# A change to a kernel

A Trainium2 kernel in raw Bass. Each change is traced through the code before it is run; then its result is given, and at the end why.

## The inputs

From the reference program:

~~~python
D_MODEL = 1024
BATCH = 1
SEQ = 512
DEPTH = 2
D_MLSTM = D_MODEL
N_MLSTM_HEADS = 4
MLSTM_HEAD_DIM = D_MLSTM // N_MLSTM_HEADS
D_CONV = D_MODEL
N_CONV_GROUPS = 8
D_MIX = D_MLSTM + D_CONV
D_IN_PROJ = 2 * D_MLSTM + 2 * D_CONV
MLSTM_CONV_K = 4
CONFORMER_CONV_K = 31
CHUNK = 128
D_FF = 4 * D_MODEL
N_ADA = 6
EPS = 1e-6
DEPTH_2 = 1
HEAD_DIM = 64
A_HEADS = 8
A_KV_HEADS = 2
IDX_HEADS = 8
IDX_DIM = 64
TOPK_MAX = 256
B_HEADS = 8
B_KV_HEADS = 2
WINDOW = 128
Q_BLOCK = 128
D_FF_2 = 4 * D_MODEL
ROPE_THETA = 10000.0
RMS_EPS = 1e-6
LN_EPS = 1e-6
A_Q = A_HEADS * HEAD_DIM
A_KV = A_KV_HEADS * HEAD_DIM
IDX_Q = IDX_HEADS * IDX_DIM
B_Q = B_HEADS * HEAD_DIM
B_KV = B_KV_HEADS * HEAD_DIM
SPLIT_SIZES = (A_Q, A_KV, A_KV, IDX_Q, IDX_DIM, IDX_HEADS, B_Q, B_KV, B_KV, D_MODEL, D_MODEL)
D_IN = sum(SPLIT_SIZES)
_drawn_inputs = setup_inputs
def setup_inputs(seed=0):
    out = dict(first_inputs(seed))
    for name, value in second_inputs(seed + 1).items():
        if name != "x":
            out[name + "_2"] = value
    return out
def setup_inputs(seed=0):
    import zlib
    import numpy as np
    out = dict(_drawn_inputs(seed))
    spreads = {}
    factors = {'b_conv_m': 4.332,
     'g_mh': 3.299,
     'b_dw': 3.629,
     'b_cn': 6.398,
     'attn_norm_w_2': 5.682,
     'idx_k_norm_w_2': 8.0,
     'idx_k_norm_b_2': 8.0,
     'sinks_2': 33.28,
     'mlp_norm_w_2': 3.331,
     'final_norm_w_2': 8.011}
    for name, (base, spread) in spreads.items():
        noise = np.random.default_rng([zlib.crc32(name.encode()), seed]).standard_normal(out[name].shape)
        drawn = base * np.exp(spread * noise) if base else spread * noise
        out[name] = __import__('jax').numpy.asarray(drawn.astype(out[name].dtype))
    for name, factor in factors.items():
        out[name] = (out[name] * factor).astype(out[name].dtype)
    return out
~~~

## The kernel

This version passes the check below. Parts that the changes do not touch are left out, as marked.

~~~python
from contextlib import ExitStack
import numpy as np
import concourse.bass as bass
from concourse import mybir
ALU = mybir.AluOpType
ACT = mybir.ActivationFunctionType
F32 = mybir.dt.float32
F32R = mybir.dt.float32r
P = 128
T = 512
D = 1024
NT = D // P
# ... lines 13 to 28 left out
I_GLU, I_XM, I_V, I_Q, I_K, I_GATE, I_Z, I_OUT, I_FF = 0, 16, 24, 26, 28, 30, 32, 40, 56
# ... lines 30 to 36 left out
V_BADA, V_GPREM, V_GPOSTM, V_GPREF, V_GPOSTF, V_BCM, V_GMH, V_BDW, V_GCN, V_BCN = 0, 48, 56, 64, 72, 80, 88, 96, 104, 112
V_WCM, V_WDW = 128, 160
PARAM_DMAS = 15
class Signal:
    def __init__(self, sem, layer=0, group=0):
        self.sem, self.layer, self.group = sem, layer, group
# ... lines 43 to 52 left out
class Steps:
    def __init__(self, eng, sem):
        self.eng, self.sem, self.n, self.loops, self.began = eng, sem, 0, [], []
    def did(self, instruction):
        instruction.then_inc(self.sem, 1)
        self.n += 1
        return self.n
    def wait(self, n=None):
        v = self.n if n is None else n
        for register, per in self.loops:
            v = register * per + v
        self.eng.wait_ge(self.sem, v)
# ... lines 65 to 67 left out
    def leave(self, times):
        _, per = self.loops.pop()
# ... lines 70 to 127 left out
LAYER = layer_plan()
# ... lines 129 to 135 left out
J_OUT = J_BRANCH + 8
J_FF = J_OUT + 8
# ... lines 138 to 167 left out
SECOND = second_plan()
USED_FIRST = 2 * RING
def program(nc, w, out):
    ctx = ExitStack()
    with ctx:
# ... lines 173 to 176 left out
        def sem(name):
            return ctx.enter_context(nc.semaphore(name))
# ... lines 179 to 200 left out
        ident = sb("ident", [P, P])
        ones = sb("ones", [P, P])
        upper = sb("upper", [P, P])
        cols = sb("cols", [P, T])
# ... lines 205 to 210 left out
        scale = sb("scale", [P, 4 * NT])
        shift = sb("shift", [P, 2 * NT])
# ... lines 213 to 225 left out
        PM = [ps(f"side{i}") for i in range(4)]
# ... lines 227 to 242 left out
        one_row = ones[0:HEADS, 0:1].to_broadcast([HEADS, T])
# ... lines 244 to 281 left out
        done = Signal(sem("product_done"), LAYER.used[-1], 2 * FF_CHUNKS)
# ... lines 283 to 290 left out
        cols_done = Signal(sem("param_columns_done"), 1)
        ada_loaded = [Signal(sem(f"ada_loaded{b}"), 0, 16 * ADA_GROUP) for b in range(2)]
        ada_used = Signal(sem("ada_used"), 0, ADA_GROUP)
# ... lines 294 to 300 stand in the diff
        x_ready = Signal(sem("x_ready"), 16)
        hv_ready = Signal(sem("h_value_ready"), 16)
        hh_ready = Signal(sem("h_high_ready"), 16)
# ... lines 304 to 396 left out
        dve_sem = sem("vector_steps")
# ... lines 398 to 406 left out
        def square(m, t):
            return tile(SH if m == 1 else SF, t)
        def wait(eng, place, signal, n):
            eng.wait_ge(signal.sem, place.value(signal, n))
# ... lines 411 to 427 left out
        def _(sp):
# ... lines 429 to 431 left out
            def load(plan, i, src, dst=None):
# ... lines 433 to 435 left out
                sp.dma_start(slot if dst is None else dst(slot), src).then_inc(loaded[chunk_slot(i)].sem, 16)
# ... lines 437 to 466 left out
            for l in range(LAYERS):
# ... lines 468 to 471 left out
                def param(dst, src):
                    sp.dma_start(dst, src).then_inc(params_loaded.sem, 16)
# ... lines 474 to 484 left out
                for p in range(4):
                    load_pair(LAYER, I_GLU + 4 * p, w_in, 0, 3 * D + p * CW)
                    load_pair(LAYER, I_GLU + 4 * p + 2, w_in, 0, 2 * D + p * CW, load_params if p == 0 else None)
                    if l == 0:
                        load_ada(l, unit_cols(ADA_FIRST + p), ADA_FIRST + p)
                for p in range(4):
                    load_pair(LAYER, I_XM + 2 * p, w_in, 0, p * CW)
                for i0, name in ((I_V, "w_v"), (I_Q, "w_q"), (I_K, "w_k")):
                    for c in range(2):
                        load(LAYER, i0 + c, w[name][l, 2 * c:2 * c + 2].rearrange("h (k p) e -> p (h k) e", p=P))
                for c, (r0, r1) in enumerate(((0, 2048), (2048, 3072))):
                    n = (r1 - r0) // T
                    load(LAYER, I_GATE + c,
                         w["w_gates"][l, r0:r1, :].rearrange("(a p h) g -> p a (h g)", p=P, h=HEADS),
                         lambda slot: gate_weights(slot, n))
                for p in range(4):
                    load_pair(LAYER, I_Z + 2 * p, w_in, 0, D + p * CW)
                def w_out(r, c):
                    return w["w_out"][l, r:r + KC * P, c:c + CW]
                for p in range(4):
                    load_pair(LAYER, I_OUT + 2 * p, w_out, D, p * CW)
                for p in range(4):
                    load_pair(LAYER, I_OUT + 8 + 2 * p, w_out, 0, p * CW)
# ... lines 508 to 511 left out
                with sp.Fori(0, FF) as g:
                    place = Place(l, g)
                    load_group(LAYER, I_FF,
# ... lines 515 to 523 left out
            for p, (col, n) in enumerate(PROJ):
                if n == CW:
                    load_pair(SECOND, 2 * p, w_in_2(n), 0, col)
                else:
                    for kh in range(2):
                        load(SECOND, 2 * p + kh, rows_of(w_in_2(n)(kh * KC * P, col)), lambda slot: slot[:, :, 0:n])
# ... lines 530 to 540 left out
            for p in range(4):
                for b, name in enumerate(("w_branch_a_2", "w_branch_b_2")):
                    load(SECOND, J_BRANCH + 2 * p + b, rows_of(w[name][0, :, p * CW:(p + 1) * CW]))
            for p in range(4):
                load_pair(SECOND, J_OUT + 2 * p, lambda r, c: w["w_out_2"][0, r:r + KC * P, c:c + CW], 0, p * CW)
            with sp.Fori(0, FF) as g:
                place = Place(LAYERS, g)
                load_group(SECOND, J_FF,
# ... lines 549 to 557 left out
        def _(pool):
            pool.memset(ones[:], 1.0).then_inc(pool_sem, 1)
            pool.memset(ident[:], 0.0).then_inc(pool_sem, 1)
# ... lines 561 to 565 left out
            pool.affine_select(out=ident[:], in_=ident[:], compare_op=ALU.not_equal, fill=1.0, base=0,
# ... lines 567 to 576 left out
            def low_part(place, plan, i):
                if i in plan.plain:
                    return
                n = plan.width.get(i, CW)
                s = chunk_slot(i)
# ... lines 582 to 592 stand in the diff
                    self.added = 0
                def add(self, place, n):
                    for u in range(self.added, min(self.added + n, TAPS)):
                        t = SHARED + u % SHARES
# ... lines 597 to 599 left out
                            wait(pool, place, tap_used, u + 1 - SHARES)
                        wait(pool, place, tap_ready, u + 1)
                        pool.tensor_tensor(tile(SC, t), tile(SC, t), tap[u % 4], ALU.add).then_inc(tap_used.sem, 1)
                    self.added = min(self.added + n, TAPS)
# ... lines 604 to 610 stand in the diff
                taps.add(place, 12)
                for i in range(I_Z, I_OUT + AHEAD):
                    low_part(place, LAYER, i)
                    taps.add(place, 4)
                for hd in range(HEADS):
                    low_part(place, LAYER, I_OUT + AHEAD + hd)
                    wait(pool, place, sqn_ready, 2 * hd + 2)
                    pool.tensor_tensor(head_square(2 * hd), head_square(2 * hd), head_square(2 * hd + 1),
# ... lines 619 to 644 stand in the diff
            def high_part(place, plan, i):
                if i in plan.plain:
                    return
# ... lines 648 to 651 left out
            class Ahead:
                def __init__(self, plan, made):
                    self.plan, self.made = plan, made
                def of(self, place, i, last=None):
                    upto = i + AHEAD + 1
                    if last is not None:
# ... lines 658 to 664 left out
            def deviation(place, sums, n, signal):
                act.activation(root[:, 0:sums.shape[1]], sums, ACT.Sqrt, bias=eps_col,
                               scale=1.0 / n).then_inc(signal.sem, 1)
            def norm_stats(place, m, src, ready):
                for t in range(NT):
                    ready(t)
                    act.activation(square(m, t), src(t), ACT.Square).then_inc(sq_ready.sem, 1)
# ... lines 672 to 674 left out
            def split_high(place, n, move=None):
                for t in range(NT):
                    wait(act, place, hv_ready, 8 * n + t + 1)
                    if move is not None:
# ... lines 679 to 682 left out
            def mlp_group(place, plan, ahead, i0, o0, sums=None, last=None):
# ... lines 684 to 692 left out
                if sums is None:
# ... lines 694 to 706 left out
            class Taps:
                def __init__(self):
                    self.made = 0
                def first(self, place):
                    for t in range(SHARED, NT):
                        wait_taken(act, place, o_glua(t))
                        act.activation(tile(SC, t), gated(t, 0, T), ACT.Identity, bias=cols[:, V_BDW + t:V_BDW + t + 1],
                                       scale=cols[:, V_WDW + t:V_WDW + t + 1]).then_inc(tap_first.sem, 1)
                def make(self, place, n):
                    for u in range(self.made, min(self.made + n, TAPS)):
# ... lines 717 to 720 left out
                        act.activation(tap[u % 4], gated(t, k, T), ACT.Identity,
                                       scale=cols[:, at:at + 1]).then_inc(tap_ready.sem, 1)
# ... lines 723 to 726 left out
            for i in range(AHEAD):
                high_part(Place(), LAYER, i)
            for l in range(LAYERS):
                place = Place(l)
                ahead = Ahead(LAYER, AHEAD)
                norm_stats(place, 0, lambda t: X[:, t, :], lambda t: wait(act, place, x_ready, t + 1))
                split_high(place, 0, lambda t: shift[:, t:t + 1])
                for p in range(4):
                    for t in (2 * p, 2 * p + 1):
                        ahead.of(place, I_GLU + 4 * p + t % 2)
                        wait_done(act, place, LAYER, o_glub(t))
# ... lines 738 to 740 left out
                def silu_short(t):
                    wait(act, place, c4_ready, t + 1)
                    act.activation(tile(SF, t), tile(SF, t), ACT.Silu,
                                   bias=cols[:, V_BCM + t:V_BCM + t + 1]).then_inc(xc_ready.sem, 1)
                taps = Taps()
                wait(act, place, ada_summed, 1 + (ADA_GLU if l == 0 else 2 * ADA_UNITS))
                for t in range(NT):
                    o = O_XM + t
                    ahead.of(place, I_XM + t)
                    wait_done(act, place, LAYER, o)
# ... lines 751 to 757 left out
                for hd in range(HEADS):
                    for t in (2 * hd, 2 * hd + 1):
# ... lines 760 to 763 left out
                        wait_done(act, place, LAYER, o)
# ... lines 765 to 770 left out
                for t in range(NT):
                    o = O_Q + t
                    ahead.of(place, I_Q + t // 4)
                    wait_done(act, place, LAYER, o)
                    act.activation(tile(SH, t), bank(o)[:], ACT.Copy).then_inc(taken[o % 4].sem, 1)
                    taps.make(place, 1)
                for hd in range(HEADS):
                    ahead.of(place, I_K + hd // 2)
                    wait_done(act, place, LAYER, O_K + 2 * hd + 1)
# ... lines 780 to 801 left out
                for t in range(NT):
                    o = O_Z + t
                    ahead.of(place, I_Z + t)
                    wait_done(act, place, LAYER, o)
# ... lines 806 to 830 left out
                def conv_share(t):
                    o = o_outa(t)
                    wait_done(act, place, LAYER, o)
# ... lines 834 to 839 left out
                act.activation(em_cols, em_cols, ACT.Exp, scale=-1.0).then_inc(em_ready.sem, 1)
# ... lines 841 to 845 left out
                for t in range(NT):
                    wait(act, place, cy_ready, t + 1)
                    act.activation(tile(SC, t), tile(SC, t), ACT.Silu, scale=cols[:, V_GCN + t:V_GCN + t + 1],
                                   bias=cols[:, V_BCN + t:V_BCN + t + 1]).then_inc(ca_ready.sem, 1)
# ... lines 850 to 899 left out
            def swap(src, dst, signal, quadrants=4):
                for q in range(quadrants):
                    p0, p1 = q * 32, (q ^ 1) * 32
                    act.activation(dst[p0:p0 + 32, :], src[p1:p1 + 32, :], ACT.Copy).then_inc(signal.sem, 1)
            def rope(r):
                o = ROPED[r]
                ahead.of(place, 2 * PAIR_OF[o])
                wait_done(act, place, SECOND, o)
# ... lines 908 to 912 left out
            wait_done(act, place, SECOND, U_IK)
# ... lines 914 to 923 left out
            act.activation(ik_rstd, ik_rstd, ACT.Exp, scale=-0.5).then_inc(ik_rstd_ready.sem, 1)
# ... lines 925 to 927 left out
            def token_values(k, o):
                ahead.of(place, 2 * PAIR_OF[o])
                wait_done(act, place, SECOND, o)
# ... lines 931 to 943 left out
            for t in range(2 * NT):
                o = U_GA + t
                ahead.of(place, 2 * PAIR_OF[o])
                wait_done(act, place, SECOND, o)
# ... lines 948 to 1008 left out
        def _(dve):
            steps = Steps(dve, dve_sem)
            pending = []
            def ada_take():
                while pending:
                    place, k, dst = pending.pop()
# ... lines 1015 to 1041 left out
            def refine(sums, n, count, signal):
# ... lines 1043 to 1051 left out
                dve.scalar_tensor_tensor(y, q, 1.5, y, ALU.add, ALU.mult).then_inc(signal.sem, 1)
# ... lines 1053 to 1057 left out
            def normalise(place, m, n, gain, move):
# ... lines 1059 to 1062 left out
                def low(t):
                    wait(dve, place, hh_ready, 8 * n + t + 1)
                    dve.scalar_tensor_tensor(tile_r(SB_, t), va[:, t % 2, :], move(t), tile_r(SA, t).bitcast(F32),
                                             ALU.add, ALU.subtract).then_inc(hs_ready.sem, 1)
# ... lines 1067 to 1073 left out
            def residual(place, m, x0, slot, gain):
                token_rstd(place, m)
                for t in range(0, NT, 2):
# ... lines 1077 to 1080 left out
                    for u in (t, t + 1):
                        steps.wait(steps.n - 1 + u - t)
                        dve.scalar_tensor_tensor(X[:, u, :], PB[u % 4][:], gain(u), X[:, u, :],
                                                 ALU.mult, ALU.add).then_inc(x_ready.sem, 1)
            def mlp_group(place, plan, o0, k0, between=None, dst=lambda t: tile(SE, t)):
# ... lines 1086 to 1098 left out
                for t in range(NT):
                    if between is not None and t % 2 == 0:
# ... lines 1101 to 1103 left out
                    dve.tensor_tensor(dst(t), bank(o)[:], dst(t), ALU.add).then_inc(taken[o % 4].sem, 1)
            def clear_y(place):
                steps.did(dve.memset(region_f[:, SE:SE + SLOT], 0.0))
            def conv_pair(place, t0, taps, weight, src, dst, bias, signal, begin=0, end=None):
                end = taps if end is None else end
                steps.wait()
                for k in range(begin, end):
                    for t in (t0, t0 + 1):
                        wk = cols[:, weight + k * NT + t:weight + k * NT + t + 1]
                        running = PM[2 + t % 2][:]
                        sum_in = tile(dst, t) if k == begin else running
                        sum_out = tile(dst, t) if k == end - 1 else running
                        if k == 0:
                            ins = dve.tensor_scalar(sum_out, src(t, k, T), wk, bias(t), ALU.mult, ALU.add)
                        else:
                            if k > begin:
                                steps.wait(steps.n - 1 if k < taps - 1 or t == t0 else steps.n)
                            ins = dve.scalar_tensor_tensor(sum_out, src(t, k, T), wk, sum_in, ALU.mult, ALU.add)
# ... lines 1122 to 1127 left out
            def long_conv(place, t0, begin=0, end=CONV_C):
                conv_pair(place, t0, CONV_C, V_WDW, gated, SC, lambda t: cols[:, V_BDW + t:V_BDW + t + 1], cv_ready,
# ... lines 1130 to 1142 left out
            for l in range(LAYERS):
                place = Place(l)
                md = mod[l]
                wait(dve, place, cols_done, 1)
                steps.did(dve.tensor_copy(cols[:, 0:V_BCN + NT], PM[0][:, 0:V_BCN + NT]))
                steps.did(dve.tensor_copy(cols[:, V_WCM:V_WDW + CONV_C * NT], PM[0][:, V_WCM:V_WDW + CONV_C * NT]))
                steps.wait()
                steps.did(dve.tensor_tensor(md[:, 0:16], md[:, 0:16], cols[:, V_BADA:V_BADA + 16], ALU.add))
                steps.wait()
# ... lines 1152 to 1157 stand in the diff
                steps.did(dve.memset(region_f[:, SE:SF].rearrange("p (t c) -> p t c", t=NT)[:, :, 0:CONV_M - 1], 0.0))
                def modulation(k, slot=SG):
                    if l == 0:
                        ada_unit(place, k, md[:, 4 * k:4 * k + 4], slot)
                def glu(p):
                    for t in (2 * p, 2 * p + 1):
                        o = o_glua(t)
                        wait_taken(dve, place, o_glub(t))
                        wait_done(dve, place, LAYER, o)
# ... lines 1167 to 1174 left out
                                          ALU.subtract).then_inc(xms_ready.sem, 1)
                def xc_low(*tiles):
                    for t in tiles:
# ... lines 1178 to 1183 stand in the diff
                modulation(5)
                long_conv(place, 0, 0, 14)
                glu(1)
                modulation(6)
                long_conv(place, 0, 14, 29)
                glu(2)
                modulation(7)
                long_conv(place, 0, 29)
# ... lines 1192 to 1197 stand in the diff
                if l:
                    long_conv(place, 2, 20, 24)
                short_conv(place, 2)
# ... lines 1201 to 1212 left out
                dve.tensor_scalar(gt, PM[0][0:8, :], bgate, None, ALU.add).then_inc(gates_biased.sem, 1)
# ... lines 1214 to 1217 left out
                steps.did(dve.tensor_tensor_scan(gb, one_row, glf, 0.0, ALU.mult, ALU.add))
# ... lines 1219 to 1224 left out
                steps.did(dve.tensor_tensor(m_row, gb, negM, ALU.add))
# ... lines 1226 to 1228 left out
                for t in range(NT):
                    wait(dve, place, cmean, t + 1)
                    dve.scalar_tensor_tensor(tile(SC, t), PM[t % 2][:], -1.0 / P, tile(SC, t), ALU.mult,
                                             ALU.add).then_inc(cxc_ready.sem, 1)
                def diagonal(h):
                    wait(dve, place, bc_done, h + 1)
                    for j in range(BLK):
                        a_col = a_cols[:, j * HEADS + h:j * HEADS + h + 1]
                        dve.scalar_tensor_tensor(dg[j], PM[0][:, j * P:(j + 1) * P], a_col, upper[:],
                                                 ALU.add, ALU.add).then_inc(dg_ready.sem, 1)
# ... lines 1239 to 1264 left out
                def centred(h):
                    wait(dve, place, hm_mean, h + 1)
                    wait(dve, place, ho_ready, 2 * h + 2)
                    for t in (2 * h, 2 * h + 1):
                        dve.scalar_tensor_tensor(tile(SG, t), PM[1][:], -1.0 / (2 * P), tile(SG, t), ALU.mult,
                                                 ALU.add).then_inc(xcn_ready.sem, 1)
                def head_gate(h):
                    for t in (2 * h, 2 * h + 1):
                        wait(dve, place, sqn_ready, t + 1)
                        dve.scalar_tensor_tensor(tile(SG, t), tile(SG, t), cols[:, V_GMH + t:V_GMH + t + 1],
# ... lines 1275 to 1323 left out
                        head_low(t - 1)
                head_low(NT - 1)
                for t in range(NT):
# ... lines 1327 to 1350 stand in the diff
                    steps.enter(g, per_group)
                    inner = Place(l, g)
                    def between(n):
# ... lines 1354 to 1357 left out
                    mlp_group(inner, LAYER, O_FF, 0, between if l == 0 else None)
                    steps.leave(FF)
                residual(place, 3, 16, SE, lambda t: scale[:, 3 * NT + t:3 * NT + t + 1])
            place = Place(LAYERS)
            dve.wait_ge(cols_2.sem, 1)
            steps.did(dve.tensor_copy(cols[:, 0:3 * NT], PM[0][:, 0:3 * NT]))
            steps.did(dve.tensor_scalar(neg_sink, PM[0][:, 3 * NT:4 * NT], -1.0, None, ALU.mult))
            steps.wait()
            def normalise_2(m, n, gain):
                token_rstd(place, m)
                def value(t):
                    dve.scalar_tensor_tensor(va[:, t % 2, :], X[:, t, :], cols[:, gain + t:gain + t + 1], rb,
# ... lines 1370 to 1381 left out
            def rope(r, dst):
# ... lines 1383 to 1391 left out
                for to, p0, p1 in dst:
                    dve.tensor_tensor(to, v[p0:p1, :], s[p0:p1, :], ALU.add).then_inc(roped.sem, 1)
# ... lines 1394 to 1405 left out
            dve.scalar_tensor_tensor(ik_c, PM[1][0:HD, :], -1.0 / HD, ik_raw[0:HD, :], ALU.mult,
                                     ALU.add).then_inc(ik_centred.sem, 1)
# ... lines 1408 to 1412 left out
            dve.tensor_scalar(ik_c, ik_c, idx_gain, idx_move, ALU.mult, ALU.add).then_inc(ik_normed.sem, 1)
# ... lines 1414 to 1417 left out
            for e in range(2):
                dve.tensor_tensor(IKD[e * HD:(e + 1) * HD, :], ik_c, ik_tmp, ALU.add).then_inc(ik_ready.sem, 1)
# ... lines 1420 to 1457 left out
            def logits(u):
# ... lines 1459 to 1470 left out
                dve.tensor_tensor_reduce(LG[u % 4][:, 0:n], PM[u % 2][:, 0:n], mask, -1.0 / 8, first,
                                         ALU.add, ALU.min, neg_max(u)).then_inc(logit_ready.sem, 1)
# ... lines 1473 to 1478 left out
            def block_out(wd):
# ... lines 1480 to 1492 left out
                dve.tensor_tensor(OSB[wd % 2].rearrange("p (h d) -> p h d", h=8),
                                  bank(o)[:].rearrange("p (h d) -> p h d", h=8),
                                  recip.unsqueeze(2).to_broadcast([P, 8, HD]), ALU.mult).then_inc(taken[o % 4].sem, 1)
# ... lines 1496 to 1517 left out
            for t in range(NT + 1):
                if t < NT:
# ... lines 1520 to 1523 left out
                    wait_done(dve, place, SECOND, ya)
                    dve.tensor_tensor(va[:, t % 2, :], bank(ya)[:], tile(SF, t), ALU.mult).then_inc(taken[ya % 4].sem, 1)
                    wait_done(dve, place, SECOND, yb)
# ... lines 1527 to 1529 left out
                    dve.tensor_tensor(va[:, t % 2, :], va[:, t % 2, :], sqt[:, t % 2, :], ALU.add).then_inc(mix_value.sem, 1)
# ... lines 1531 to 1534 left out
            for t in range(NT):
                o = U_OUT + t
                wait_done(dve, place, SECOND, o)
                dve.tensor_tensor(X[:, t, :], bank(o)[:], X[:, t, :], ALU.add).then_inc(taken[o % 4].sem, 1)
            normalise_2(1, 1, NT)
            with dve.Fori(0, FF - 1) as g:
                steps.enter(g, 0)
                mlp_group(Place(LAYERS, g), SECOND, U_FF, 0, dst=lambda t: X[:, t, :])
                steps.leave(FF - 1)
            mlp_group(Place(LAYERS, FF - 1), SECOND, U_FF, 0, dst=lambda t: X[:, t, :])
# ... lines 1545 to 1550 left out
            for t in range(NT):
                dve.scalar_tensor_tensor(tile(SE, t), X[:, t, :], cols[:, 2 * NT + t:2 * NT + t + 1], rb,
# ... lines 1553 to 1557 left out
        def _(pe):
# ... lines 1559 to 1562 left out
            def use_chunk(place, plan, i, jobs, need=None, width=P):
                wait(pe, place, low_ready, plan.split(i))
                s = chunk_slot(i)
                for o, parts, start, stop in jobs:
                    if start:
                        wait_bank(pe, place, o)
                    for n, (kk, c, (hs, ls), k) in enumerate(parts):
                        if need is not None:
# ... lines 1571 to 1583 left out
            class Need:
                def __init__(self, waiting):
                    self.waiting, self.seen = waiting, set()
                def __call__(self, k):
                    if k not in self.seen:
                        self.seen.add(k)
                        self.waiting(k)
            def token_sums(sums, squares, start, stop):
                for s in range(BLK):
                    ins = pe.matmul(sums[:, s:s + 1], squares[:, s * P:(s + 1) * P], ones[:, 0:1],
                                    start=start and s == 0, stop=stop and s == BLK - 1)
                return ins
            def spread(dst, columns):
                for s in range(BLK):
# ... lines 1598 to 1613 stand in the diff
                    ins = pe.matmul(PM[1][:, c:c + 1], ada_acc[:, c * P:(c + 1) * P], ones[:, 0:1], start=True, stop=True)
                ins.then_inc(ada_cols.sem, 1)
            def mlp_group(place, plan, i0, o0, k0, between=None):
                h = Need(lambda k: wait(pe, place, hs_ready, 8 + k + 1))
# ... lines 1618 to 1620 left out
                for p in range(4):
                    use_pair(place, plan, i0 + 8 + 2 * p, o0 + NT + 2 * p, (SC, SD), f)
                    if between is not None:
# ... lines 1624 to 1626 left out
            pe.transpose(PM[0][:, 0:NT], c_rows, ident[0:NT, 0:NT]).then_inc(c_cols.sem, 1)
            for t in range(NT):
                if t >= 4:
                    pe.wait_ge(x_ready.sem, t - 3)
                for s in range(BLK):
                    ins = pe.transpose(PB[t % 4][:, s * P:(s + 1) * P], x_rows[:, s, t * P:(t + 1) * P], ident[:])
# ... lines 1633 to 1635 left out
            for l in range(LAYERS):
                place = Place(l)
                wait(pe, place, params_loaded, 16 * PARAM_DMAS)
                settled(pe)
# ... lines 1640 to 1646 stand in the diff
                    use_pair(place, LAYER, I_GLU + 4 * p + 2, o_glua(2 * p), (SA, SB_), h)
                    if l == 0:
                        ada_columns(place, ADA_FIRST + p)
                for p in range(4):
                    use_pair(place, LAYER, I_XM + 2 * p, O_XM + 2 * p, (SA, SB_), h)
                for i0, o0, ready, slots in ((I_V, O_V, xms_ready, (SG, SH)), (I_Q, O_Q, xcs_ready, (SG, SF)),
                                             (I_K, O_K, xcs_ready, (SG, SF))):
                    x = Need(lambda k: wait(pe, place, ready, k + 1))
                    for c in range(2):
                        use_chunk(place, LAYER, i0 + c,
# ... lines 1657 to 1659 left out
                def value_transposes(j):
# ... lines 1661 to 1664 left out
                    for q in range(4):
                        ins = pe.transpose(bank(O_VT + j)[:, q * P:(q + 1) * P],
                                           xm(4 * (j % 2) + q, CONV_M - 1 + j // 2 * P, P), ident[:])
                    ins.then_inc(vtr_done.sem, 1)
                n = 0
                for i, kinds in ((I_GATE, (0, 1)), (I_GATE + 1, (2,))):
# ... lines 1671 to 1686 left out
                wait_used(pe, place, LAYER, I_GATE + 1)
                pe.sem_inc(gates_done.sem, 1)
                z = Need(lambda k: None)
                def gate_product(c):
                    use_half(place, LAYER, I_Z + c // 2 * 2, O_Z + c // 2 * 2, (SA, SB_), c % 2, z)
                def conv_mean(t):
# ... lines 1693 to 1700 left out
                    pe.matmul(PM[t % 2][:], ones[:], tile(SC, t), start=True, stop=True).then_inc(cmean.sem, 1)
                def conv_var(t):
# ... lines 1703 to 1705 left out
                    token_sums(PM[2][:, t * BLK:(t + 1) * BLK], tile(SD, t), True, True).then_inc(cvar.sem, 1)
                gate_product(0)
                wait(pe, place, gates_biased, 1)
                pe.matmul(PM[1][0:P - HEADS, :], ident[0:8, HEADS:P], gt, start=True, stop=True).then_inc(fg_done.sem, 1)
# ... lines 1710 to 1712 left out
                for s in range(BLK):
                    for n, row in enumerate((a_row, m_row)):
                        at = (n * BLK + s) * HEADS
                        ins = pe.transpose(PM[1][:, at:at + HEADS], row[:, s * P:(s + 1) * P], ident[0:HEADS, 0:HEADS])
# ... lines 1717 to 1737 left out
                def stabiliser(hd):
# ... lines 1739 to 1742 left out
                    pe.matmul(PM[0][:], ident[0:HEADS, hd:hd + 1].to_broadcast([HEADS, P]), negM,
# ... lines 1744 to 1754 left out
                def head_mean(hd):
                    wait(pe, place, ho_ready, 2 * hd + 2)
                    for e in range(2):
                        ins = pe.matmul(PM[1][:], ones[:], tile(SG, 2 * hd + e), start=e == 0, stop=e == 1)
                    ins.then_inc(hm_mean.sem, 1)
                a = Need(lambda k: wait(pe, place, cas_ready, k + 1))
                def conv_product(c):
                    if c == 0:
                        wait(pe, place, cy_ready, NT)
                    use_half(place, LAYER, I_OUT + c // 2 * 2, o_outa(c // 2 * 2), (SD, SC), c % 2, a)
# ... lines 1765 to 1769 left out
                for hd in range(HEADS):
# ... lines 1771 to 1786 left out
                    for s in range(BLK):
                        for j in range(s + 1):
                            ins = pe.matmul(PM[1][:, s:s + 1], prob[:, j, s * P:(s + 1) * P], ones[:, 0:1],
# ... lines 1790 to 1806 left out
                def head_var(hd):
                    wait(pe, place, pair_sums, hd + 1)
                    token_sums(PM[3][:, hd * BLK:(hd + 1) * BLK], head_square(2 * hd), True, True).then_inc(hm_var.sem, 1)
# ... lines 1810 to 1823 left out
                for p in range(4):
                    use_half(place, LAYER, I_OUT + 8 + 2 * p, O_OUTH + 2 * p, (SF, SG), 0, y)
                    if l == 0 and p:
                        ada_columns(place, ADA_GLU + p - 1)
# ... lines 1828 to 1847 stand in the diff
                wait_taken(pe, place, o)
                if k:
                    pe.wait_ge(vt_ready.sem, k)
                for s in range(BLK):
                    ins = pe.transpose(PM[3][:, s * P:(s + 1) * P], relu_s[k][:, s * P:(s + 1) * P], ident[:])
                ins.then_inc(vt_done.sem, 1)
            for p, (col, n) in enumerate(PROJ):
                o = FIRST_OF[p]
                if n == CW:
                    use_pair(place, SECOND, 2 * p, o, (SA, SB_), need)
                else:
                    for kh in range(2):
                        use_chunk(place, SECOND, 2 * p + kh,
                                  [(o, [(kk, 0, (SA, SB_), KC * kh + kk) for kk in range(KC)], kh == 0, kh == 1)],
                                  need, n)
                if p == 3:
                    wait_taken(pe, place, U_IK)
                    for s in range(BLK):
                        ins = pe.transpose(PM[0][:, s * IH:(s + 1) * IH], ik_raw[HD:IK, s * P:(s + 1) * P],
                                           ident[HD:IK, HD:IK])
                    ins.then_inc(iw_done.sem, 1)
                    pe.matmul(PM[1][0:HD, :], ones[0:HD, 0:HD], ik_raw[0:HD, :], start=True, stop=True).then_inc(ik_mean.sem, 1)
                if p == 4:
                    pe.wait_ge(ik_squared.sem, 1)
                    pe.matmul(PM[2][0:HD, :], ones[0:HD, 0:HD], ik_tmp, start=True, stop=True).then_inc(ik_var.sem, 1)
# ... lines 1873 to 1902 left out
            def transposes(u):
# ... lines 1904 to 1908 left out
                for s in range(unit_keys(u) // P):
                    ins = pe.transpose(PM[2 + u % 2][:, s * P:(s + 1) * P], LG[u % 4][:, s * P:(s + 1) * P], ident[:])
# ... lines 1911 to 1924 left out
            def back(wd):
# ... lines 1926 to 1928 left out
                for j in range(4):
                    ins = pe.transpose(bank(o + 1)[:, j * P:(j + 1) * P], OSB[wd % 2][:, j * P:(j + 1) * P], ident[:])
# ... lines 1931 to 1944 left out
            for p in range(4):
                for b in range(2):
                    o = U_BR + 4 * p + 2 * b
                    use_chunk(place, SECOND, J_BRANCH + 2 * p + b,
                              [(o + m, [(kk, m * P, (SA, SB_), 4 * b + kk) for kk in range(KC)], True, True)
                               for m in range(2)])
# ... lines 1951 to 1961 stand in the diff
                if t < 4:
                    wait_bank(pe, place, o)
                else:
                    pe.wait_ge(out_ready[t % 2].sem, (t - 4) // 2 + 1)
                for s in range(BLK):
                    ins = pe.transpose(bank(o)[:, s * P:(s + 1) * P], tile(SE, t)[:, s * P:(s + 1) * P], ident[:])
# ... lines 1968 to 1986 left out
~~~

## The check

Each version is built for the chip and then run in the instruction-level simulator with its race detector on. The run must end, and the outputs must be finite and agree with the reference within bounds. A version can fail by a data race, a semaphore race, a deadlock, NaN or inf, wrong values, a read of memory that it has not written, or a refusal by the build. The simulator fills memory that was never written with NaN and refuses most reads of bytes that still belong to an earlier tile.

## Change 1, to the kernel above

~~~diff
--- before.py
+++ after.py
@@ -294,7 +294,7 @@
         ada_summed = Signal(sem("ada_summed"), 0, ADA_GROUP)
         ada_cols = Signal(sem("ada_columns"), 0, ADA_GROUP)
         sq_ready = Signal(sem("square_ready"), 32)
-        sq_sums = Signal(sem("square_sums"), 2 * (NT - 2))
+        sq_sums = Signal(sem("square_sums"), 4 * (NT - 2))
         pair_sums = Signal(sem("head_square_sums"), HEADS)
         sq_summed = Signal(sem("squares_summed"), 4)
         r_ready = Signal(sem("rstd_ready"), 4)
@@ -582,11 +582,11 @@
                 wait(pool, place, high_ready, plan.split(i))
                 pool.tensor_tensor(ring_low[:, s, :, 0:n], ring_f[:, s, :, 0:n], ring_high[:, s, :, 0:n].bitcast(F32),
                                    ALU.subtract).then_inc(low_ready.sem, 1)
-            def sum_squares(place, m, chain):
+            def sum_squares(place, m):
                 for t in range(1, NT - 1):
                     wait(pool, place, sq_ready, 8 * m + t + 1)
                     if t > 1:
-                        wait(pool, place, sq_sums, (NT - 2) * chain + t - 1)
+                        wait(pool, place, sq_sums, (NT - 2) * m + t - 1)
                     pool.tensor_tensor(square(m, 0), square(m, 0), square(m, t), ALU.add).then_inc(sq_sums.sem, 1)
             class Taps:
                 def __init__(self):
@@ -604,7 +604,11 @@
             for l in range(LAYERS):
                 place = Place(l)
                 taps = Taps()
-                for i in range(I_GATE):
+                early = 2 if l else 0
+                for i in range(early):
+                    low_part(place, LAYER, i)
+                sum_squares(place, 0)
+                for i in range(early, I_GATE):
                     low_part(place, LAYER, i)
                     if i >= TAPS_FROM:
                         taps.add(place, 2 if i < I_V else 3)
@@ -619,26 +623,29 @@
                                        ALU.add).then_inc(pair_sums.sem, 1)
                 for i in range(I_OUT + AHEAD + HEADS, I_FF):
                     low_part(place, LAYER, i)
-                sum_squares(place, 1, 0)
+                sum_squares(place, 1)
+                sum_squares(place, 2)
                 with pool.Fori(0, FF) as g:
                     for i in range(I_FF, I_FF + FF_CHUNKS):
                         low_part(Place(l, g), LAYER, i)
-                sum_squares(place, 3, 1)
+                sum_squares(place, 3)
             place = Place(LAYERS)
             low_part(place, SECOND, 0)
+            low_part(place, SECOND, 1)
+            sum_squares(place, 0)
             pool.memset(mask_pair, 0.0).then_inc(pool_sem, 1)
             pool.wait_ge(pool_sem, 9)
             pool.affine_select(out=mask_own, in_=mask_own, compare_op=ALU.is_ge, fill=NEG, base=0,
                                pattern=[[-1, P]], channel_multiplier=1).then_inc(masks_ready.sem, 1)
             pool.affine_select(out=mask_before, in_=mask_before, compare_op=ALU.is_ge, fill=NEG, base=-1,
                                pattern=[[1, P]], channel_multiplier=-1).then_inc(masks_ready.sem, 1)
-            for i in range(1, J_FF):
+            for i in range(2, J_FF):
                 low_part(place, SECOND, i)
-            sum_squares(place, 1, 0)
+            sum_squares(place, 1)
             with pool.Fori(0, FF) as g:
                 for i in range(J_FF, J_FF + FF_CHUNKS):
                     low_part(Place(LAYERS, g), SECOND, i)
-            sum_squares(place, 2, 1)
+            sum_squares(place, 2)
         @block.scalar
         def _(act):
             steps = Steps(act, act_sem)
@@ -1152,6 +1159,19 @@
                 steps.did(dve.scalar_tensor_tensor(scale[:, 0:NT], md[:, 8:16], 1.0, cols[:, V_GPREM:V_GPREM + NT],
                                                    ALU.add, ALU.mult))
                 steps.did(dve.tensor_copy(shift[:, 0:NT], md[:, 0:NT]))
+                def add_bias(a, b):
+                    steps.wait()
+                    steps.did(dve.tensor_tensor(md[:, a:b], md[:, a:b], cols[:, V_BADA + a:V_BADA + b], ALU.add))
+                    steps.wait()
+                def gate_gain(dst, m, g):
+                    steps.did(dve.tensor_tensor(scale[:, dst * NT:(dst + 1) * NT], md[:, m * NT:(m + 1) * NT],
+                                                cols[:, g:g + NT], ALU.mult))
+                def post_mixer():
+                    gate_gain(1, 2, V_GPOSTM)
+                    steps.did(dve.tensor_copy(shift[:, NT:2 * NT], md[:, 3 * NT:4 * NT]))
+                def pre_hidden():
+                    steps.did(dve.scalar_tensor_tensor(scale[:, 2 * NT:3 * NT], md[:, 4 * NT:5 * NT], 1.0,
+                                                       cols[:, V_GPREF:V_GPREF + NT], ALU.add, ALU.mult))
                 steps.wait()
                 normalise(place, 0, 0, lambda t: scale[:, t:t + 1], lambda t: shift[:, t:t + 1])
                 steps.did(dve.memset(region_f[:, SD:SE].rearrange("p (t c) -> p t c", t=NT)[:, :, 0:CONV_C - 1], 0.0))
@@ -1178,6 +1198,11 @@
                         wait(dve, place, xch_ready, t + 1)
                         dve.tensor_tensor(tile_r(SF, t), tile(SF, t), tile_r(SG, t).bitcast(F32),
                                           ALU.subtract).then_inc(xcs_ready.sem, 1)
+                if l:
+                    add_bias(16, 48)
+                    post_mixer()
+                    pre_hidden()
+                    gate_gain(3, 5, V_GPOSTF)
                 late = 14 if l == 0 else 24
                 modulation(4)
                 glu(0)
@@ -1192,6 +1217,9 @@
                 long_conv(place, 2, 0, 14)
                 glu(3)
                 ada_take()
+                if l == 0:
+                    add_bias(16, 32)
+                    post_mixer()
                 if l:
                     long_conv(place, 2, 14, 20)
                 short_conv(place, 0)
@@ -1327,24 +1355,21 @@
                     o = O_OUTH + t
                     if t % 2 == 0:
                         modulation(ADA_GLU + t // 2, SB_)
+                    if l == 0 and t == 5:
+                        add_bias(32, 40)
+                        pre_hidden()
                     wait_taken(dve, place, o_outa(t))
                     wait_done(dve, place, LAYER, o)
                     dve.tensor_tensor(tile(SA, t), bank(o)[:], tile(SA, t), ALU.add).then_inc(taken[o % 4].sem, 1)
                 ada_take()
-                steps.wait()
-                steps.did(dve.tensor_tensor(md[:, 16:48], md[:, 16:48], cols[:, V_BADA + 16:V_BADA + 48], ALU.add))
-                steps.wait()
-                for dst, m, g in ((1, 2, V_GPOSTM), (3, 5, V_GPOSTF)):
-                    steps.did(dve.tensor_tensor(scale[:, dst * NT:(dst + 1) * NT], md[:, m * NT:(m + 1) * NT],
-                                                cols[:, g:g + NT], ALU.mult))
-                steps.did(dve.scalar_tensor_tensor(scale[:, 2 * NT:3 * NT], md[:, 4 * NT:5 * NT], 1.0,
-                                                   cols[:, V_GPREF:V_GPREF + NT], ALU.add, ALU.mult))
-                steps.did(dve.tensor_copy(shift[:, NT:2 * NT], md[:, 3 * NT:4 * NT]))
                 for t in range(NT):
                     wait_taken(dve, place, O_OUTH + t)
                 steps.wait()
                 residual(place, 1, 8, SA, lambda t: scale[:, NT + t:NT + t + 1])
                 normalise(place, 2, 1, lambda t: scale[:, 2 * NT + t:2 * NT + t + 1], lambda t: shift[:, NT + t:NT + t + 1])
+                if l == 0:
+                    add_bias(40, 48)
+                    gate_gain(3, 5, V_GPOSTF)
                 clear_y(place)
                 with dve.Fori(0, FF) as g:
                     per_group = DVE_GROUP if l == 0 else 0
@@ -1598,16 +1623,28 @@
                     ins = pe.matmul(dst[:, s * P:(s + 1) * P], columns[:, s:s + 1].to_broadcast([P, P]), ident[:],
                                     start=True, stop=True)
                 return ins
-            def norm_sums(place, m, chain=None):
-                if chain is not None:
-                    wait(pe, place, sq_sums, (NT - 2) * (chain + 1))
+            def keep_busy(n):
+                for _ in range(n):
+                    pe.matmul(PM[1][:], ident[:], ones[:, 0:1].to_broadcast([P, T]), start=True, stop=True)
+            def norm_sums(place, m, updates=False, busy=(0, 0)):
+                if updates:
+                    for t in range(NT - 1):
+                        wait(pe, place, sq_ready, 8 * m + t + 1)
+                        keep_busy(1)
+                    wait(pe, place, sq_ready, 8 * m + NT)
+                    token_sums(PM[3], square(m, NT - 1), True, False)
+                    wait(pe, place, sq_sums, (NT - 2) * (m + 1))
+                    ins = token_sums(PM[3], square(m, 0), False, True)
+                else:
+                    wait(pe, place, sq_sums, (NT - 2) * (m + 1))
                     token_sums(PM[3], square(m, 0), True, False)
-                for t in range(NT) if chain is None else (NT - 1,):
-                    wait(pe, place, sq_ready, 8 * m + t + 1)
-                    ins = token_sums(PM[3], square(m, t), t == 0, t == NT - 1)
+                    wait(pe, place, sq_ready, 8 * m + NT)
+                    ins = token_sums(PM[3], square(m, NT - 1), False, True)
                 ins.then_inc(sq_summed.sem, 1)
+                keep_busy(busy[0])
                 wait(pe, place, r_small, m + 1)
                 spread(PM[2], inv_cols[:, 0:BLK]).then_inc(r_ready.sem, 1)
+                keep_busy(busy[1])
             def ada_columns(place, k):
                 wait(pe, place, ada_summed, k + 2)
                 for c in range(4):
@@ -1640,7 +1677,10 @@
                 for r, n in ((0, V_BCN + NT), (1, P), (2, P), (3, (CONV_C - 28) * NT)):
                     ins = pe.transpose(PM[0][:, r * P:r * P + n], rows[0:n, r, :], ident[0:n, 0:n])
                 ins.then_inc(cols_done.sem, 1)
-                norm_sums(place, 0)
+                if l == 0:
+                    norm_sums(place, 0)
+                else:
+                    norm_sums(place, 0, True, (2, 3))
                 h = Need(lambda k: wait(pe, place, hs_ready, k + 1))
                 for p in range(4):
                     use_pair(place, LAYER, I_GLU + 4 * p, o_glub(2 * p), (SA, SB_), h)
@@ -1828,20 +1868,20 @@
                     use_half(place, LAYER, I_OUT + 8 + 2 * p, O_OUTH + 2 * p, (SF, SG), 1, y)
                 if l == 0:
                     ada_columns(place, ADA_GLU + 3)
-                norm_sums(place, 1, 0)
-                norm_sums(place, 2)
+                norm_sums(place, 1, busy=(2, 0))
+                norm_sums(place, 2, True, (2, 3))
                 with pe.Fori(0, FF) as g:
                     inner = Place(l, g)
                     def between(p):
                         if p < ADA_GROUP:
                             ada_columns(inner, ADA_UNITS + p)
                     mlp_group(inner, LAYER, I_FF, O_FF, 0, between if l == 0 else None)
-                norm_sums(place, 3, 1)
+                norm_sums(place, 3, busy=(2, 0))
             place = Place(LAYERS)
             pe.wait_ge(params_2.sem, 16 * 6)
             pe.transpose(PM[0][:, 0:3 * NT], rows_2, ident[0:3 * NT, 0:3 * NT])
             pe.matmul(PM[0][:, 3 * NT:4 * NT], ones[0:1, :], sink_row, start=True, stop=True).then_inc(cols_2.sem, 1)
-            norm_sums(place, 0)
+            norm_sums(place, 0, True, (2, 3))
             need = Need(lambda k: wait(pe, place, hs_ready, k + 1))
             def values(k):
                 o = (U_AV, U_BV)[k]
@@ -1951,11 +1991,11 @@
             mixed = Need(lambda k: pe.wait_ge(mix_split.sem, k + 1))
             for p in range(4):
                 use_pair(place, SECOND, J_OUT + 2 * p, U_OUT + 2 * p, (SC, SD), mixed)
-            norm_sums(place, 1, 0)
+            norm_sums(place, 1, busy=(2, 3))
             with pe.Fori(0, FF - 1) as g:
                 mlp_group(Place(LAYERS, g), SECOND, J_FF, U_FF, 0)
             mlp_group(Place(LAYERS, FF - 1), SECOND, J_FF, U_FF, 0)
-            norm_sums(place, 2, 1)
+            norm_sums(place, 2, busy=(2, 2))
             for t in range(NT):
                 o = U_LAST + t
                 pe.wait_ge(final_ready.sem, t + 1)
~~~

### Trace

1. Hunks in order.
- `sq_sums` layer stride goes from 12 to 24.
- Pool `sum_squares(place, m)` is keyed by norm. It now also runs for norms 0 and 2. Low parts 0 and 1 go ahead of it when `l` is nonzero and in SECOND.
- DVE: the late 16:48 bias and gain block becomes `add_bias`, `gate_gain`, `post_mixer` and `pre_hidden`, called at earlier or later places. They touch `md`, `scale`, `shift` and `cols`.
- DVE end of mixer: the removed block stood between `ada_take()` and the `wait_taken` loop.
- PE: `keep_busy` writes all of `PM[1]`. `norm_sums` gains `updates` and `busy` and always waits on `sq_sums`.
- PE call sites: every norm except norm 0 of layer 0 passes a nonzero `busy`.

2. Do the `sq_sums` counts meet? In layer 0, norm 0, Pool runs t=1..6 and gives 6 increments. PE waits `6*(0+1)=6`. For t=2 Pool waits 1, for t=6 it waits 5. Norm 2 waits 13..17 inside Pool and 18 on PE; norm 3 ends at 24, which equals the stride `4 * (NT - 2)`. Layer 1 ends at 48. SECOND norms 0, 1, 2 end at 54, 60, 66. All increments come from one engine, in sequence. The counts close.

3. Does the sum cover each square once? Pool folds squares 1..6 into square 0 and PE adds square 7. With `updates`, square 7 comes first with start, then square 0 with `False, True`. `token_sums` uses start only at s==0, which clears the bits of the `PM[3]` bank; the other three columns find clear bits and overwrite, as the Trainium skill's PSUM page states. The later pass accumulates four columns. Values agree.

4. Does Pool's new write to SF tile 0 collide? ACT writes each square and signals `sq_ready`; Pool waits `8*m+t+1`. PE reads square 0 only after the sixth `sq_sums`. PE's `sq_summed` follows both token sums, and later users of SF come after the statistic on DVE. Norm 3 and the next norm 0 share SF, but the latter's squares need `x_ready` from `residual(place, 3, ...)`, which follows `token_rstd`. No overlap is visible.

5. Can Pool's new place hang? In layer 0 `early` is 0, and the squares need only X. In layer 1 low parts 0 and 1 need high parts 0 and 1. ACT makes AHEAD of them before the layer's norm. The value of AHEAD is left out. With AHEAD of 2 or more there is no cycle; with 1, high part 1 would come after `split_high` and stop everything. The printed lines do not settle this value, so no finding rests on it. Before the FF loop, Pool now sits in `sum_squares(place, 2)`, but norm 2 needs no low part of I_FF, and chunks below I_FF are already split.

6. DVE bias pieces. Layer 0: units write `md[:, 4k:4k+4]`. After `glu(3)` and `ada_take()`, units 4..7 (columns 16:32) are in, so `add_bias(16, 32)` is timely. At t=5, units 8 and 9 (32:40) are needed; modulation calls at t=0, 2, 4 have issued units 8, 9, 10, and `pending` appears to be emptied as each next unit runs (body left out). Units 10 and 11 (40:48) are in after the final `ada_take()`; `add_bias(40, 48)` comes later. Layer 1: `add_bias(16, 48)` runs after layer 0's loop filled its `md`. Each column is biased once.

7. Were waits lost with the removed block? Its `steps.wait()` calls vanish, but `steps.wait()` before `residual` remains and covers `scale` 1, 2 and `shift` 8:16. `add_bias` opens with its own wait, covering the final take before `gate_gain(3, 5, ...)`. ACT reads `shift` through `hv_ready`, issued after. This closes.

8. `keep_busy` operands: `ident[:]` and a broadcast of `ones`, both SBUF fp32, 512 fp32 output columns, exactly one bank. Legal. The question is who still reads `PM[1]` at each call.
- Layer 1 norm 0, SECOND norms: the earlier readers of `PM[1]` on DVE precede the adds, splits or residuals that feed these norms.
- Norm 2, layer 0: its matmuls follow norm 1's `wait(pe, place, r_small, 2)`, a DVE or ACT result behind `token_rstd`, which is behind the final `ada_take()`. Ordered.
- Norm 3, layer 0: `between` runs on even t, so the last is before add 6; the takes there appear to precede add 7. The body is left out.

9. Norm 1, layer 0, by hand. PE runs `ada_columns(place, ADA_GLU + 3)`, writing `PM[1][:, 0:1]` to `[:, 3:4]` and signalling `ada_cols`. It then enters `norm_sums(place, 1, busy=(2, 0))`: wait `sq_sums` 12, token sums, wait `sq_ready` 16, token sums, then `keep_busy(2)` over all of `PM[1]`, and only afterwards `wait(pe, place, r_small, m + 1)`.

10. DVE at the same time. The loop at t=6 calls `modulation(ADA_GLU + 3, SB_)`, leaving unit 11 pending. Adds 6 and 7 into SA follow, each incrementing `taken`. After the loop comes `ada_take()`, which has to move unit 11's four columns out of `PM[1]` into `md[:, 44:48]`; no earlier DVE line after t=6 can take it.

11. Is that read ordered before `keep_busy(2)`? PE's waits trace back to Pool sums and ACT squares of SA tiles 0..7. Those depend on the DVE adds, the last of which is add 7, one instruction before the take. `keep_busy` has no wait on `ada_summed`, on `dve_sem` or on `r_small`. Add 7's signal says nothing of a later DVE instruction. ACT's exact `ready` for norm 1 is left out, but the printed DVE order offers only `taken` per tile as its natural source. The old code had no `PM[1]` write here; the next was in the FF loop, behind norm 2. The suspicion stands: a PE write and a DVE read of one bank and the same columns, unordered. The Trainium skill's PSUM page calls that same-bank overlap of TensorE and VectorE a collision.

12. Weighing. Counts, sums and bias coverage hold. The AHEAD value is an unseen risk of a hang. The riskiest access is the two filler matmuls of norm 1 in layer 0 against the final `ada_take()` read of `PM[1]`, with no printed line between them. Forecast: the race detector reports a data race on `PM[1]`. Some doubt remains because the body of `ada_take` and ACT's wait are left out.

Verdict before the run: it fails with a data race (chance of passing: 35 in 100).

### Result

The version failed with a data race.

~~~text
PsumBankConflict: PSUM bank conflict (core 0): PE WRITE(side1) and the earlier DVE READ(side1) both use PSUM bank 5, partitions 0-31, and nothing orders them: the earlier instruction is DVE instruction #524 and engine PE is only synchronized with DVE instructions through #523.
Prior Instruction I-6030 : DVE TensorCopy out=[dt.float32@mod0_set+44:[[48, 128], [1, 4]]] in=[dt.float32@side1_set:[[512, 128], [1, 4]]]  update:S[vector_steps]++1
Current Instruction I-10645 :  PE Matmult out=[dt.float32@side1_set:[[512, 128], [1, 512]]] in=[dt.float32@ones_set:[[128, 128], [0, 512]], dt.float32@ident_set:[[128, 128], [1, 128]]] start_tensor_calc=True stop_tensor_calc=True tile_size=(128, 128) tile_position=(0, 0) 
~~~

## Trying a fix

Steps 9 to 11 found it: DVE #524 copies `side1` into `mod0` columns 44 to 47, the final `ada_take()`. PE's filler write knows only #523, likely add 7. The take must precede add 7, whose signal reaches the filler; this keeps `busy=(2, 0)`.

~~~diff
--- before.py
+++ after.py
@@ -1361,6 +1361,7 @@
                     wait_taken(dve, place, o_outa(t))
                     wait_done(dve, place, LAYER, o)
+                    if t == NT - 1:
+                        ada_take()
                     dve.tensor_tensor(tile(SA, t), bank(o)[:], tile(SA, t), ALU.add).then_inc(taken[o % 4].sem, 1)
-                ada_take()
                 for t in range(NT):
                     wait_taken(dve, place, O_OUTH + t)
~~~

Add 7 now follows the take, so the chain that ordered PE behind the add also covers the read of `PM[1]`. PE issues unit 11's `ada_columns` after its last product and needs no add 7 first, so no cycle is visible. Layer 1 has nothing pending. The columns still arrive before `add_bias(40, 48)`. The unseen body of `ada_take` and a hidden fault at another filler remain the risks. Chance of passing: 82 in 100.

The patched version passed the check.

The run confirms that with the take ahead of add 7 the reported conflict is gone and nothing deadlocks; the patched version was not run on a chip. The patch cures the fault and keeps every filler. It gives up an overlap: in layer 0 add 7 now waits behind the take of unit 11. That #523 is add 7, and that its signal reaches the filler through the squares, rested partly on left-out lines; the pass agrees with both.

## Why change 1 failed

The rule is the message's: two engines' accesses to one PSUM bank and the same partitions must be ordered, and a signal from the vector instruction just before a read does not cover that read. Before the change no filler existed: the tensor engine's next write to `PM[1]` came in the FF loop, behind norm 1's `r_small` wait.

A chip can be harmed. A filler landing first replaces the modulation columns by other finite data. By the Trainium skill's PSUM page, a simultaneous TensorE write and VectorE read of one bank and quadrant raises `PSUM_COLLISION` and mostly gives the reader wrong data. Not run on a chip.

The trace in hindsight. The forecast was right, and steps 9 to 11 decided it. Step 5 left the value of AHEAD open; the patched version keeps the same Pool order and passes, so that order does not hang. Step 8's reading of norm 3 rested on the left-out `between` body, and steps 10 and 11 on the left-out `ada_take`, `ada_unit` and `ready` of norm 1. The message bears out the last two. Norm 3's filler is still on `PM[1]` in the patched version, and the detector reported nothing there, which agrees with step 8.

To carry over. When filler matmuls are added ahead of a wait, find the last reader of the bank they overwrite and check that the tensor engine is already ordered after that read, by a wait of its own or through other engines, on that read or on a later compute instruction or drain of the same engine, and not merely on the instruction just before it.
